# A change to a kernel

A Trainium2 kernel in raw Bass. Each change is traced through the code before it is run; then its result is given, and at the end why.

## The inputs

From the reference program:

~~~python
D_MODEL = 1024
BATCH = 1
SEQ = 256
DEPTH = 2
HEAD_DIM = 64
N_HEADS_A = 4
N_HEADS_B = 4
N_HEADS_C = 4
N_HEADS_D = 4
N_KV_D = 2
DIFF_DIM = HEAD_DIM // 2
IDX_HEADS = 8
IDX_DIM = 64
TOPK_MAX = 256
WINDOW = 128
BLOCK = 128
D_FF = 4 * D_MODEL
D_PLE = 256
ROPE_THETA = 10000.0
EPS = 1e-6
NEG_INF = -1e30
MIX_WIDTH = (N_HEADS_A + N_HEADS_B + N_HEADS_C + N_HEADS_D) * HEAD_DIM
SPLIT_WIDTHS = (
    N_HEADS_A * HEAD_DIM, N_HEADS_A * HEAD_DIM, N_HEADS_A * HEAD_DIM,
    IDX_HEADS * IDX_DIM, IDX_DIM, IDX_HEADS,
    N_HEADS_B * HEAD_DIM, N_HEADS_B * HEAD_DIM, N_HEADS_B * HEAD_DIM,
    N_HEADS_B,
    N_HEADS_C * HEAD_DIM, N_HEADS_C * HEAD_DIM, N_HEADS_C * HEAD_DIM,
    N_HEADS_D * HEAD_DIM, N_KV_D * HEAD_DIM, N_KV_D * HEAD_DIM,
)
D_IN = sum(SPLIT_WIDTHS)
ATTN_GROUPS = ((128, 1), (512, 4), (2048, 16))
N_GROUPS = len(ATTN_GROUPS)
HEADS_PER_GROUP = 6
N_ATTN_HEADS = N_GROUPS * HEADS_PER_GROUP
ATTN_WIDTH = N_ATTN_HEADS * HEAD_DIM
def setup_inputs(seed=0):
    out = dict(first_inputs(seed))
    for name, value in second_inputs(seed + 1).items():
        if name != "x":
            out[name + "_2"] = value
    return out
def setup_inputs(seed=0):
    import zlib
    import numpy as np
    out = dict(_drawn_inputs(seed))
    spreads = {}
    factors = {'lambda_q2': 5.467,
     'diff_subln': 2.851,
     'norm_pre_mlp': 2.765,
     'norm_post_mlp': 2.983,
     'rel_bias_2': 8.0,
     'b_in_2': 8.0,
     'sinks': 4.735}
    for name, (base, spread) in spreads.items():
        noise = np.random.default_rng([zlib.crc32(name.encode()), seed]).standard_normal(out[name].shape)
        drawn = base * np.exp(spread * noise) if base else spread * noise
        out[name] = __import__('jax').numpy.asarray(drawn.astype(out[name].dtype))
    for name, factor in factors.items():
        out[name] = (out[name] * factor).astype(out[name].dtype)
    return out
~~~

## The kernel

This version passes the check below. Parts that the changes do not touch are left out, as marked.

~~~python
import math
from contextlib import ExitStack
import numpy as np
import concourse.bass as bass
from concourse import mybir
F32 = mybir.dt.float32
F32R = mybir.dt.float32r
BF16 = mybir.dt.bfloat16
I32 = mybir.dt.int32
ALU = mybir.AluOpType
ACT = mybir.ActivationFunctionType
AX = mybir.AxisListType
P = 128
DM = 1024
S = 256
TILES = S // P
DEPTH = 2
KB = DM // P
COLS = 512
UK = 4
UNIT = UK * COLS
RAW = 4
PARTS = 2
HD = 64
EPS = 1e-6
LN_EPS = 1e-5
NEG = -1e30
# ... lines 28 to 30 left out
A_Q, A_K, A_V, A_IQ, A_IK, A_IW = 0, 256, 512, 768, 1280, 1344
B_Q, B_K, B_V, B_F = 1352, 1608, 1864, 2120
C_Q, C_K, C_V = 2124, 2380, 2636
D_Q, D_K, D_V = 2892, 3148, 3276
D_IN = 3404
# ... lines 36 to 41 left out
ATTN_W = 1152
HG = 6
GROUPS = ((128, 1), (512, 4), (2048, 16))
RQ0 = 3 * ATTN_W
SEG1 = 7
LAST2 = RQ0 - 6 * COLS
IN2 = 11648
RH, RDV = 4, 512
YA_W = 384
# ... lines 51 to 53 left out
V_RET, V_GATE, V_AP, V_RP, V_OUT, V_FFN, UNITS2 = 14, 30, 46, 48, 56, 60, 104
T_QK, T_JOB, T_MIX, T_N2, T_P, T_MLP, T_PX, TS1 = 4, 11, 30, 34, 38, 40, 56, 60
T2_QK, T2_JOB, T2_YA, T2_RET, T2_YB, T2_M, T2_FX, T2_FFN, TS2 = 4, 13, 31, 34, 42, 50, 54, 58, 80
# ... lines 57 to 70 stand in the diff
    if t <= T2_QK:
        return t
    return t - (T2_YA - T2_QK) - (0 if t <= T2_RET else T2_YB - T2_RET)
class Tally:
    def __init__(self, sem, per, credit=0, step=1):
        self.sem, self.per, self.credit, self.step = sem, per, credit, step
    def at(self, blk, layer, k):
        base = self.credit + (DEPTH * self.per[0] if blk else 0)
        return layer * (self.per[blk] * self.step) + (k + base) * self.step
def constants():
    i = np.arange(P)
    c = {}
    ident = np.eye(P, dtype=np.float32)
    tri = (np.arange(S)[:, None] <= np.arange(S)[None, :]).astype(np.float32)
# ... lines 85 to 91 stand in the diff
                             np.where(i[None] > i[:, None], 0.0, NEG)], 1).astype(np.float32)
# ... lines 93 to 100 left out
    c["c_rot"] = np.ascontiguousarray(np.stack([tile_rows(np.cos(ang)), tile_rows(np.sin(ang))], 1)).astype(np.float32)
# ... lines 102 to 109 left out
    ok = np.concatenate([np.tile((dist >= 0) & (d <= w) & (d % s == 0), (HG, 1)) for w, s in GROUPS])
    c["c_onehot"] = onehot
    c["c_ok"] = np.stack([ok.astype(np.float32), np.where(ok, 0.0, NEG).astype(np.float32)], 1)
    lam0 = np.array([0.8 - 0.6 * math.exp(-0.3 * n) for n in range(DEPTH)])
# ... lines 114 to 120 stand in the diff
        def psum(name, shape):
            return ctx.enter_context(nc.psum_tensor(name, shape, F32))
        def sem(name):
            return ctx.enter_context(nc.semaphore(name))
# ... lines 125 to 128 left out
        XH = sb("XH", [P, KB, S], F32R)
        XL = sb("XL", [P, KB, S], F32R)
        MH = sb("MH", [P, UK, S], F32R)
        ML = sb("ML", [P, UK, S], F32R)
        YH = sb("YH", [P, KB, S], F32R)
        YL = sb("YL", [P, KB, S], F32R)
        gains = sb("gains", [P, 2, DM])
        arena = sb("arena", [P, 17100])
        def room(lo, *dims):
            n = int(np.prod(dims))
            ap = arena[:, lo:lo + n]
            if len(dims) == 1:
                return ap
            names = "abcd"[:len(dims)]
            kw = {names[i]: dims[i] for i in range(1, len(dims))}
            return ap.rearrange(f"p ({' '.join(names)}) -> p {' '.join(names)}", **kw)
        Z = room(0, TILES, D_IN)
        DUP = room(6808, TILES, 384)
        QT = room(7576, 21, S)
        PR = room(12952, 2, 4, S)
        PT = room(15000, 2, TILES, 512)
# ... lines 150 to 156 left out
        TMP = room(2048, TILES, COLS)
# ... lines 158 to 173 stand in the diff
        TMP2 = room(12288, TILES, COLS)
        H2 = room(0, TILES, 256)
        swap = sb("swap", [P, 2, COLS])
        BIN = swap[:]
# ... lines 178 to 188 stand in the diff
        freq = sb("freq", [P, 96])
# ... lines 190 to 199 left out
        mx, nm, ls = (sb(n, [P, 12, 4]) for n in ("mx", "nm", "ls"))
        rl, es, ds_ = (sb(n, [P, 12, 4]) for n in ("rl", "es", "ds_"))
# ... lines 202 to 207 left out
        G = psum("G", [P, 4, 512])
        T = psum("T", [P, 2, 512])
        A = psum("A", [P, 2, 512])
# ... lines 211 to 214 left out
        s_used = Tally(sem("s_used"), (UNITS1, UNITS2), credit=PARTS)
        s_half = Tally(sem("s_half"), (2, 2))
        s_evac = Tally(sem("s_evac"), (CH1, 29), credit=2)
        s_t = Tally(sem("s_t"), (TS1, TS2))
        s_thi = Tally(sem("s_thi"), (TS1 - 26, TS2 - 35))
        s_tfree = Tally(sem("s_tfree"), (TS1, TS2), credit=2)
        s_x = Tally(sem("s_x"), (3, 2), credit=1)
# ... lines 222 to 237 left out
        s_log = Tally(sem("s_log"), (len(JOBS1), len(JOBS2)))
        s_nm = Tally(sem("s_nm"), (len(JOBS1), len(JOBS2)))
        s_exp = Tally(sem("s_exp"), (len(JOBS1), len(JOBS2)), credit=2)
        s_pv = Tally(sem("s_pv"), (len(JOBS1), len(JOBS2)))
        s_o = Tally(sem("s_o"), (len(JOBS1), len(JOBS2)), credit=2)
# ... lines 243 to 245 left out
        s_gain = Tally(sem("s_gain"), (2, 4), step=16)
        s_p = Tally(sem("s_p"), (1, 0), step=16)
        s_pp = Tally(sem("s_pp"), (2, 0), credit=2)
# ... lines 249 to 255 stand in the diff
        s_ro = Tally(sem("s_ro"), (0, RH))
# ... lines 257 to 263 left out
        s_const3 = sem("s_const3")
# ... lines 265 to 268 left out
        s_sin = sem("s_sin")
# ... lines 270 to 279 stand in the diff
                sp.wait_ge(s_lo.sem, s_lo.at(blk, L, u - RAW + 1))
                dst = raw[:, slot, 0:kb * cols].rearrange("p (k n) -> p k n", n=cols)
                return sp.dma_start(dst, src).then_inc(s_raw[slot].sem, 16)
# ... lines 283 to 285 left out
            def const(dst, src, sem_=s_const):
                sp.dma_start(dst, src).then_inc(sem_, 16)
# ... lines 288 to 335 left out
            with sp.Fori(0, DEPTH) as L:
# ... lines 337 to 349 left out
                    w_in_chunks(i, 0, 0, 0)
# ... lines 351 to 376 stand in the diff
# ... lines 377 to 419 left out
        def size(blk, c):
# ... lines 421 to 424 left out
            if c in (V_AP, V_AP + 1):
# ... lines 426 to 434 stand in the diff
# ... lines 435 to 445 left out
        def pair(n):
            return A[:, :, :] if n == 2 else G[:, 2 * n:2 * n + 2, :]
        @block.tensor
        def _(pe):
# ... lines 450 to 467 left out
            def bank_pair(n, cols=COLS):
                return lambda m: pair(n)[:, m, 0:cols]
            def chunk(blk, L, i, c, group, cols=COLS, hx=XH, lx=XL):
                for k in range(2):
                    unit(blk, L, i, c + k, hx, lx, UK * k, UK, cols, bank_pair(group, cols), k == 0, k == 1)
            def transposes(blk, L, i, t, blocks):
                pe.wait_ge(s_tfree.sem, s_tfree.at(blk, L, 2 * i + t - 1))
                for n, src in enumerate(blocks):
                    tr = nc.tensor.transpose(T[:, t % 2, n * P:(n + 1) * P], src, ident[:])
                tr.then_inc(s_t.sem, 1)
            def both(src, blocks):
                return [src[:, m, b * P:(b + 1) * P] for b in blocks for m in range(TILES)]
            def first_chunk(blk, L, c, t, xh, x, group=0):
                for k, (ready, n) in enumerate(((s_xh, xh), (s_x, x))):
                    pe.wait_ge(ready.sem, ready.at(blk, L, n))
                    turn(blk, L, 0, t + 2 * k, X[:, :, k * COLS:(k + 1) * COLS], UK)
# ... lines 484 to 493 stand in the diff
            def job_outputs(blk, L, q, jobs, t0):
                kind, m, x = jobs[q]
                pe.wait_ge(s_tfree.sem, s_tfree.at(blk, L, t0 + job_end(jobs, q)))
# ... lines 497 to 521 stand in the diff
            pe.wait_ge(s_xin, 64)
            pe.wait_ge(s_bvec, 1)
            def logits1(L, q):
                kind, m, x = JOBS1[q]
# ... lines 526 to 529 left out
                if kind in "CD":
# ... lines 531 to 537 stand in the diff
                    dst = logit(q, u)
                    if kind == "C":
                        qb, kb = 13 + u // 2, 15 + u // 2
                        part = slice(32 * (2 * x + u % 2), 32 * (2 * x + u % 2) + 32)
# ... lines 542 to 555 left out
# ... lines 556 to 574 stand in the diff
                    if beside:
                        beside(q, False)
                    if q < len(jobs):
                        logits(L, q)
                    if beside:
                        beside(q, True)
                    if 1 <= q <= len(jobs):
                        job_turn(blk, L, q - 1, jobs, t0, probs)
                    if q >= 2:
                        job_outputs(blk, L, q - 2, jobs, t0)
# ... lines 585 to 680 left out
            with pe.Fori(0, DEPTH) as L:
                def w_in_chunk(i, c, u):
                    pe.wait_ge(s_evac.sem, s_evac.at(1, L, 2 * i + c - 1))
                    chunk(1, L, i, u, c % 2)
                first_chunk(1, L, 0, 0, 0, 0)
                with pe.Fori(0, 2) as i:
                    for c in range(1, 3):
# ... lines 688 to 703 stand in the diff
                            o = A[:, h % 2, 0:S] if kt == 0 else A[:, h % 2, S:S + P]
                            mm = nc.tensor.matmul(o, QTR[:, 8 + 2 * h + b, kt * P:(kt + 1) * P],
                                                  QTR[:, 2 * h + b, kt * P:S], start=b == 0, stop=b == 1)
                    mm.then_inc(s_sc.sem, 1)
                def outputs(h):
                    v = lambda kt: VR[:, kt, h * RDV:(h + 1) * RDV]
# ... lines 710 to 723 stand in the diff
# ... lines 724 to 782 left out
        def _(act):
            def act_(out_, in_, func, **kw):
                return nc.scalar.activation(out_, in_, func, **kw)
            def hi(blk, L, i, c):
                n, slot = size(blk, c), c % RAW
                act.wait_ge(s_raw[slot].sem, landed(blk, L, i, c))
                act.wait_ge(s_used.sem, s_used.at(blk, L, 4 * i + c - 1))
                act_(whi[:, c % PARTS, 0:n], raw[:, slot, 0:n], ACT.Copy).then_inc(s_hi.sem, 1)
            def his(blk, L, i, *cs):
                for c in cs:
                    hi(blk, L, i, c)
# ... lines 794 to 805 left out
            def turn_copy(blk, L, t, n, dst):
                for b in range(0, n, 2):
# ... lines 808 to 810 left out
                    act_(dst[:, b:b + k, :], T[:, tt % 2, 0:k * S].rearrange("p (k s) -> p k s", s=S),
                         ACT.Copy).then_inc(s_tfree.sem, 1)
            def root(blk, L, k, norm, n):
                act.wait_ge(s_ms.sem, s_ms.at(blk, L, k))
                act_(stat[:, 1, norm, 0:n], stat[:, 0, norm, 0:n], ACT.Sqrt).then_inc(s_sd.sem, 1)
            def exps(blk, L, q, jobs, probs):
# ... lines 817 to 840 stand in the diff
                const(subln, a["diff_subln"].rearrange("l n -> (l n)").partition_broadcast(P))
            act.sem_inc(s_exp.sem, s_exp.credit)
            act.wait_ge(s_tab, 1)
            act_(lsum, lsum, ACT.Exp).then_inc(s_le, 1)
# ... lines 845 to 847 left out
# ... lines 848 to 856 stand in the diff
                hi(0, L, 0, 0)
                turn_hi(0, L, 0, 2, UK, XH[:, UK:KB], gain=prec[:, 0, UK:KB])
                hi(0, L, 0, 1)
                act.wait_ge(s_x.sem, s_x.at(0, L, 0))
# ... lines 861 to 864 left out
                def project(i, c, cols=COLS):
                    act.wait_ge(s_used.sem, s_used.at(0, L, 4 * i + 2 * c + 2))
                    for m in range(TILES):
                        dst = Z[:, m, c * COLS:c * COLS + cols] if isinstance(i, int) else \
                            Z[:, m, bass.ds(i * 1024 + c * COLS, cols)]
                        src = pair(2 if c == CH1 - 1 else c % 2)[:, m, 0:cols]
                        ins = act_(dst, src, ACT.Copy, scale=stat[:, 2, 0, m:m + 1])
                    ins.then_inc(s_evac.sem, 1)
# ... lines 873 to 934 left out
                def inner(i, j, used, bank=0):
                    act.wait_ge(s_used.sem, s_used.at(0, L, 4 * i + used))
                    for m in range(TILES):
                        ins = act_(H[:, m, :], pair(bank)[:, m, :], ACT.Relu, scale=stat[:, 2, 3, m:m + 1])
# ... lines 939 to 945 stand in the diff
# ... lines 946 to 969 left out
            with act.Fori(0, DEPTH) as L:
# ... lines 971 to 974 left out
# ... lines 975 to 988 stand in the diff
                    act.wait_ge(s_evac.sem, s_evac.at(1, L, c + 1))
                    act_(dst, src, func).then_inc(s_sz.sem, 1)
# ... lines 991 to 1031 left out
                root(1, L, 6, 3, 2)
# ... lines 1033 to 1039 stand in the diff
                tt(lamv[:, n * 128:n * 128 + 64], lamv[:, n * 128:n * 128 + 64], lamv[:, n * 128 + 64:n * 128 + 128], ALU.mult)
            pool.drain()
            half = 16
# ... lines 1043 to 1068 left out
            with pool.Fori(0, DEPTH) as L:
# ... lines 1070 to 1077 left out
                ts(cur[:, 8:12], cur[:, 4:8], 1.0 / SCALE["D"], None, ALU.mult).then_inc(s_cur.sem, 1)
# ... lines 1079 to 1089 left out
                pool.wait_ge(s_evac.sem, s_evac.at(0, L, CH1))
                rope(pool, nc.gpsimd, RTP, D_K, 2, HD, 0)
                pool.drain()
                for kv in range(2):
                    for r in range(2):
# ... lines 1095 to 1100 stand in the diff
            def lo(blk, L, i, c):
                n, slot = size(blk, c), c % RAW
                dve.wait_ge(s_hi.sem, s_hi.at(blk, L, 4 * i + c + 1))
                tt(wlo[:, c % PARTS, 0:n], raw[:, slot, 0:n], whi[:, c % PARTS, 0:n].bitcast(F32),
                   ALU.subtract).then_inc(s_lo.sem, 1)
            def los(blk, L, i, *cs):
                for c in cs:
                    lo(blk, L, i, c)
# ... lines 1109 to 1129 left out
            def prep(blk, L, q, jobs):
# ... lines 1131 to 1141 stand in the diff
                if kind == "D":
# ... lines 1143 to 1145 left out
                if kind == "D":
# ... lines 1147 to 1155 stand in the diff
                    nc.vector.tensor_copy(dst[:, q % 2, kt, 0:w], T[:, t % 2, 0:w]).then_inc(s_tfree.sem, 1)
# ... lines 1157 to 1168 stand in the diff
                nc.vector.reciprocal(rl[:, q, :], ls[:, q, :])
                dve.drain()
                src = A[:, q % 2, 0:4 * HD].rearrange("p (u d) -> p u d", d=HD)
# ... lines 1172 to 1184 left out
            def run_jobs(blk, L, jobs, t0, dst, beside=None):
                for q in range(len(jobs) + 2):
                    if q < len(jobs):
                        prep(blk, L, q, jobs)
                    if 1 <= q <= len(jobs):
                        copy_turned(blk, L, q - 1, jobs, t0, dst)
                    if q >= 2:
                        outputs(blk, L, q - 2, jobs)
                    if beside:
                        beside(q)
# ... lines 1195 to 1211 left out
                stt(out=sind[:], in0=turns, scalar=-c, in1=sind[:], op0=ALU.mult, op1=ALU.add)
# ... lines 1213 to 1230 stand in the diff
            dve.drain()
            dve.sem_inc(s_xh.sem, 1)
            dve.sem_inc(s_x.sem, 1)
# ... lines 1234 to 1246 left out
            with dve.Fori(0, DEPTH) as L:
# ... lines 1248 to 1252 left out
                invert(0, L, 1, 0, 2).then_inc(s_rs.sem, 1)
# ... lines 1254 to 1260 stand in the diff
                for r in range(2):
# ... lines 1262 to 1306 left out
                    ts(LF[:, 4], LF[:, 3], -1.0 / SCALE["B"], None, ALU.mult).then_inc(s_lf.sem, 1)
# ... lines 1308 to 1318 left out
                def beside(q):
                    if q == 0:
                        lo(0, L, 0, 13)
                    elif q == 3:
                        dve.wait_ge(s_evac.sem, s_evac.at(0, L, CH1))
                        rope(dve, nc.vector, RT, D_Q, 4, HD, 0).then_inc(s_rope.sem, 1)
                    if q in (0, 1, 4, 5):
                        pick(1, TOPK // 4)
                    if q == 5:
                        mask(1)
                    elif q in (6, 7):
                        lo(0, L, 0, 8 + q)
# ... lines 1331 to 1405 left out
            with dve.Fori(0, DEPTH) as L:
                turn_lo(1, L, 0, 0, KB, XH, XL)
                los(1, L, 0, 0, 1)
# ... lines 1409 to 1433 stand in the diff
                    cos, sin = (rot[:, n].unsqueeze(2).to_broadcast([P, TILES, 2, P]) for n in range(2))
                    u = RTR[:]
                    tt(u[:, 0], x2, sin, ALU.mult)
                    tt(u[:, 1], x1, sin, ALU.mult)
                    dve.drain()
                    tt(x1, x1, cos, ALU.mult)
                    tt(x2, x2, cos, ALU.mult)
                    dve.drain()
# ... lines 1442 to 1460 stand in the diff
# ... lines 1461 to 1586 left out
~~~

## The check

Each version is built for the chip and then run in the instruction-level simulator with its race detector on. The run must end, and the outputs must be finite and agree with the reference within bounds. A version can fail by a data race, a semaphore race, a deadlock, NaN or inf, wrong values, a read of memory that it has not written, or a refusal by the build. The simulator fills memory that was never written with NaN and refuses most reads of bytes that still belong to an earlier tile.

## Change 1, to the kernel above

~~~diff
--- before.py
+++ after.py
@@ -57,14 +57,17 @@
 JOBS1 = [("B", 0, 0), ("A", 0, 0), ("B", 1, 0), ("C", 0, 0), ("C", 1, 0), ("C", 0, 1), ("C", 1, 1),
          ("A", 1, 0), ("D", 0, 0), ("D", 1, 0)]
 Q_TURN_C, Q_TURN_D = 1, 5
-JOBS2 = [("E", m, h) for h in range(HG) for m in range(TILES)]
+JOBS2 = [("E", m, pair) for pair in range(HG // 2) for m in range(TILES)]
+ATT_UNITS = 8
 MIXCOL = {"A": 0, "B": 256, "C": 512, "D": 768}
 SCALE = {"A": HD ** -0.5, "B": HD ** -0.5, "C": (HD // 2) ** -0.5, "D": HD ** -0.5, "E": HD ** -0.5}
 def job_banks(jobs, q):
-    between = 2 * (q >= Q_TURN_C) + 2 * (q >= Q_TURN_D) if jobs is JOBS1 else 0
+    if jobs is JOBS2:
+        return sum(2 * (m + 1) for _, m, _ in jobs[:q])
+    between = 2 * (q >= Q_TURN_C) + 2 * (q >= Q_TURN_D)
     return sum(m + 1 for _, m, _ in jobs[:q]) + between
 def job_end(jobs, q):
-    return job_banks(jobs, q) + jobs[q][1] + 1
+    return job_banks(jobs, q) + (2 if jobs is JOBS2 else 1) * (jobs[q][1] + 1)
 def split_no(blk, t):
     if blk == 0:
         return t if t <= T_QK else t - (T_MIX - T_QK)
@@ -85,7 +88,6 @@
     causal = np.where(np.arange(S)[None, :] <= np.arange(S)[:, None], 0.0, NEG).astype(np.float32)
     tile_rows = lambda a: np.ascontiguousarray(a.reshape(TILES, P, -1).transpose(1, 0, 2))
     c["c_ident"] = ident
-    c["c_flip"] = np.ascontiguousarray(ident[::-1])
     c["c_tri"] = tile_rows(tri)
     c["c_causal"] = tile_rows(causal)
     c["c_masks"] = np.stack([np.where(i[None] <= i[:, None], 0.0, NEG),
@@ -114,7 +116,7 @@
     c["c_lam"] = np.concatenate([lam0, 1.0 - lam0]).astype(np.float32)
     return c
 def program(nc, a, out):
-    bias_rows = nc.dram_tensor("bias_rows", (2, 18, 512), F32R, kind="Internal").ap()
+    bias_rows = nc.dram_tensor("bias_rows", (18, P, 512), F32, kind="Internal").ap()
     with ExitStack() as ctx:
         def sb(name, shape, dt=F32):
             return ctx.enter_context(nc.sbuf_tensor(name, shape, dt))
@@ -158,16 +160,18 @@
         PP = room(4096, TILES, DM)
         SG = room(8192, TILES, COLS)
         PB = room(14400, TILES, D_PLE)
-        Z2 = room(0, TILES, RQ0)
+        ZQK = room(0, TILES, 2 * ATTN_W)
+        ZV = room(4608, TILES, ATTN_W)
         QT2 = room(6912, 18, S)
-        PR2 = room(11520, 2, 3, S)
-        PT2 = room(13056, 2, TILES, 384)
+        PR2 = room(11520, 2, 3, P), room(12288, 2, 3, S)
+        PT2 = room(13824, 2, 1, 384), room(14592, 2, TILES, 384)
+        YA = room(16128, TILES, YA_W)
         BR = YH, YL
         QK = room(0, TILES, 2048)
         VR = room(4096, TILES, 2048)
         QTR = room(8192, 16, S)
         SCT = room(12288, RH, 384)
-        RTR = room(13056, 2, TILES, 2, P)
+        RTR = gains[:].rearrange("p a b -> p (a b)")[:, 0:1024].rearrange("p (a m h d) -> p a m h d", a=2, m=TILES, h=2)
         GZ = room(8192, TILES, COLS)
         SZ = room(9216, TILES, COLS)
         M = room(10240, TILES, DM)
@@ -178,11 +182,12 @@
         tri = swap[:, 0].rearrange("p (m s) -> p m s", m=TILES)
         causal = swap[:, 1].rearrange("p (m s) -> p m s", m=TILES)
         ident = sb("ident", [P, P])
-        flip = sb("flip", [P, P], F32R)
         identb = sb("identb", [P, P], BF16)
         maskb = sb("maskb", [P, 2, P], BF16)
         amask = sb("amask", [P, TILES, S], BF16)
         decay = sb("decay", [P, RH, 2, P])
+        rowsb = decay[0:18].rearrange("p a b c -> p (a b c)")[:, 0:512]
+        rowsb_of = lambda g: decay[HG * g:HG * g + HG].rearrange("p a b c -> p (a b c)")[:, 0:512]
         rot = sb("rot", [P, 2, TILES, P])
         cosd = sb("cosd", [P, TILES, 96])
         sind = sb("sind", [P, TILES, 96])
@@ -249,7 +254,7 @@
         s_sg = Tally(sem("s_sg"), (4, 0))
         s_sgf = Tally(sem("s_sgf"), (2, 0), credit=1)
         s_bin = [Tally(sem(f"s_bin{n}"), (0, n0), step=16) for n, n0 in ((0, 12), (1, 11))]
-        s_br = [Tally(sem(f"s_br{n}"), (0, 6), step=32) for n in (0, 1)]
+        s_br = [Tally(sem(f"s_br{n}"), (0, 2 - n), step=16) for n in (0, 1)]
         s_rot = Tally(sem("s_rot"), (0, 4))
         s_sc = Tally(sem("s_sc"), (0, RH))
         s_sd2 = Tally(sem("s_sd2"), (0, RH))
@@ -270,10 +275,13 @@
         s_bmm = sem("s_bmm")
         s_bvec = sem("s_bvec")
         s_brow = sem("s_brow")
+        s_dec = sem("s_dec")
+        s_seen = sem("s_seen")
+        s_tile = sem("s_tile")
         s_le = sem("s_le")
         s_out = sem("s_out")
         block = ctx.enter_context(nc.Block())
-        N_CONST, N_CONST2 = 7, 5
+        N_CONST, N_CONST2 = 7, 4
         @block.sync
         def _(sp):
             def unit(blk, L, u, src, kb, cols, slot):
@@ -351,26 +359,16 @@
                 for k in range(2):
                     unit(1, L, 12 + k, rows(w, L, 512 * k, UK, 6 * COLS, LAST2), UK, LAST2, k)
                 bias_in(6, 6 * COLS, LAST2, 0)
-                sp.wait_ge(s_x.sem, s_x.at(1, L, 0))
-                for n, name in enumerate(("ln1_g_2", "ln1_b_2")):
-                    sp.dma_start(gains[:, n:n + 1, :], a[name][bass.ds(L, 1), :].partition_broadcast(P)).then_inc(
-                        s_gain.sem, 16)
                 w_in_chunks(0, V_RET, 7, RQ0, 1)
-                sp.wait_ge(s_brow, 32)
-                sp.wait_ge(s_t.sem, s_t.at(1, L, T2_QK))
-                for q, (_, m, h) in enumerate(JOBS2):
-                    if q >= 2:
-                        sp.wait_ge(s_log.sem, s_log.at(1, L, q - 1))
-                    n = (m + 1) * P
-                    for part in range(2):
-                        src = bass.AP(bias_rows.tensor, (18 * part + h) * 512 + (1 - m) * P,
-                                      [[1, P], [HG * 512, 3], [1, n]]).bitcast(F32)
-                        sp.dma_start(BR[part][:, 3 * (q % 2):3 * (q % 2) + 3, 0:n].bitcast(F32), src).then_inc(s_br[q % 2].sem, 16)
                 with sp.Fori(0, 3) as i:
                     w_in_chunks(i, V_RET + 2, 8, RQ0 + COLS)
                 w_in_chunks(0, V_RET + 14, 14, RQ0 + 7 * COLS, 1)
                 with sp.Fori(0, 4) as i:
                     w_in_chunks(i, V_GATE, 15, RQ0 + 8 * COLS)
+                sp.wait_ge(s_rot.sem, s_rot.at(1, L, 4))
+                for n, name in enumerate(("ln1_g_2", "ln1_b_2")):
+                    sp.dma_start(gains[:, n:n + 1, :], a[name][bass.ds(L, 1), :].partition_broadcast(P)).then_inc(
+                        s_gain.sem, 16)
                 for n in range(2):
                     unit(1, L, V_AP + n, rows(a["w_attn_proj_2"], L, 0, 3, n * COLS, COLS), 3, COLS, (V_AP + n) % RAW)
                 for n in range(8):
@@ -426,9 +424,13 @@
                 return 3 * COLS
             small_unit = c >= UNITS2 - 2 or (c >= V_FFN + 4 and c % RAW < 2)
             return 2 * COLS if small_unit else UNIT
-        def logit_set(q):
-            g = G[:, 2 * (q % 2):2 * (q % 2) + 2, :]
-            return g.rearrange("p b (u s) -> p (b u) s", s=S)
+        def logit_set(q, x):
+            m = JOBS2[q][1]
+            n = (m + 1) * P
+            g = G[:, 2 * x:2 * x + 2, :].rearrange("p b s -> p (b s)")
+            return g[:, 0:3 * n].rearrange("p (g s) -> p g s", g=3)
+        def heads_out(q):
+            return T[:, (T2_JOB + job_end(JOBS2, q)) % 2, 0:P]
         def logit(q, u):
             return G[:, 2 * (q % 2) + u % 2, u // 2 * S:(u // 2 + 1) * S]
         def rope(eng, engine, scratch, col, heads, d, tab):
@@ -484,10 +486,10 @@
                 for k in range(2):
                     pe.wait_ge(s_tfree.sem, s_tfree.at(blk, L, t + 2 + 2 * k))
                     unit(blk, L, 0, c + k, XH, XL, UK * k, UK, COLS, bank_pair(group), k == 0, k == 1)
-            def second_chunk(blk, L, c, between):
-                unit(blk, L, 0, c, XH, XL, 0, UK, COLS, bank_pair(0), True, False)
+            def second_chunk(blk, L, c, between, group=0):
+                unit(blk, L, 0, c, XH, XL, 0, UK, COLS, bank_pair(group), True, False)
                 between()
-                unit(blk, L, 0, c + 1, XH, XL, UK, UK, COLS, bank_pair(0), False, True)
+                unit(blk, L, 0, c + 1, XH, XL, UK, UK, COLS, bank_pair(group), False, True)
             def turn(blk, L, i, t, src, nblocks, per=2):
                 for b in range(0, nblocks, per):
                     transposes(blk, L, i, t + b // per, both(src, range(b, min(b + per, nblocks))))
@@ -497,25 +499,36 @@
                 if jobs is JOBS1 and q == 0:
                     pe.wait_ge(s_evac.sem, s_evac.at(0, L, CH1))
                 pe.wait_ge(s_o.sem, s_o.at(blk, L, q - 1))
-                for u in range(3 if kind == "E" else 4):
+                if kind == "E":
+                    for h in range(2):
+                        for g in range(3):
+                            for kt in range(m + 1):
+                                mm = nc.tensor.matmul(heads_out(q)[:, h * HD:(h + 1) * HD],
+                                                      PT2[m][:, h, kt, g * P:(g + 1) * P],
+                                                      ZV[:, kt, (g * HG + 2 * x + h) * HD:][:, 0:HD],
+                                                      start=g == 0 and kt == 0, stop=g == 2 and kt == m)
+                    mm.then_inc(s_pv.sem, 1)
+                    return
+                for u in range(4):
                     for kt in range(m + 1):
-                        if kind == "E":
-                            v = Z2[:, kt, 2 * ATTN_W + (u * HG + x) * HD:][:, 0:HD]
-                            mm = nc.tensor.matmul(A[:, q % 2, 0:HD], PT2[:, q % 2, kt, u * P:(u + 1) * P], v,
-                                                  start=(u == 0 and kt == 0), stop=(u == 2 and kt == m))
-                        else:
-                            col = {"A": A_V + u * HD, "B": B_V + u * HD, "D": D_V + u // 2 * HD,
-                                   "C": C_V + (2 * (u // 2) + x) * HD}[kind]
-                            mm = nc.tensor.matmul(A[:, q % 2, u * HD:(u + 1) * HD], PT[:, q % 2, kt, u * P:(u + 1) * P],
-                                                  Z[:, kt, col:col + HD], start=kt == 0, stop=kt == m)
+                        col = {"A": A_V + u * HD, "B": B_V + u * HD, "D": D_V + u // 2 * HD,
+                               "C": C_V + (2 * (u // 2) + x) * HD}[kind]
+                        mm = nc.tensor.matmul(A[:, q % 2, u * HD:(u + 1) * HD], PT[:, q % 2, kt, u * P:(u + 1) * P],
+                                              Z[:, kt, col:col + HD], start=kt == 0, stop=kt == m)
                 mm.then_inc(s_pv.sem, 1)
             def job_turn(blk, L, q, jobs, t0, probs):
                 kind, m, _ = jobs[q]
                 pe.wait_ge(s_exp.sem, s_exp.at(blk, L, q + 1))
                 for kt in range(m + 1):
                     t = t0 + job_banks(jobs, q) + kt
-                    transposes(blk, L, 0, t, [probs[:, q % 2, u, kt * P:(kt + 1) * P]
-                                              for u in range(3 if kind == "E" else 4)])
+                    transposes(blk, L, 0, t, [probs[:, q % 2, u, kt * P:(kt + 1) * P] for u in range(4)])
+            def pair_turn(L, q, kt):
+                m = JOBS2[q][1]
+                pe.wait_ge(s_exp.sem, s_exp.at(1, L, q + 1))
+                pe.wait_ge(s_o.sem, s_o.at(1, L, q))
+                for h in range(2):
+                    t = T2_JOB + job_banks(JOBS2, q) + 2 * kt + h
+                    transposes(1, L, 0, t, [PR2[m][:, h, g, kt * P:(kt + 1) * P] for g in range(3)])
             pe.wait_ge(s_bconst, 48)
             nc.tensor.matmul(T[0:18, 0, :], arena[0:32, 256:274], arena[0:32, 512:1024], start=True, stop=True).then_inc(s_bmm, 1)
             pe.sem_inc(s_used.sem, s_used.credit)
@@ -531,7 +544,7 @@
                     q0 = Q_TURN_C if kind == "C" else Q_TURN_D
                     pe.wait_ge(s_tfree.sem, s_tfree.at(0, L, T_JOB + job_banks(JOBS1, q0)))
                 if kind == "B":
-                    pe.wait_ge(s_const3, 64)
+                    pe.wait_ge(s_const3, 48)
                     pe.wait_ge(s_lf.sem, s_lf.at(0, L, 3))
                 pe.wait_ge(s_exp.sem, s_exp.at(0, L, q - 1))
                 for u in range(4):
@@ -556,19 +569,15 @@
                     mm = nc.tensor.matmul(dst[:, m * P:n], identb[:], maskb[:, 0], start=False, stop=True)
                 mm.then_inc(s_log.sem, 1)
             def logits2(L, q):
-                _, m, h = JOBS2[q]
+                _, m, j = JOBS2[q]
                 n = (m + 1) * P
-                part = slice(HD * (h % 2), HD * (h % 2) + HD)
-                pe.wait_ge(s_exp.sem, s_exp.at(1, L, q - 1))
-                pe.wait_ge(s_br[q % 2].sem, s_br[q % 2].at(1, L, q // 2 + 1))
-                dst = logit_set(q)
+                pe.wait_ge(s_nm.sem, s_nm.at(1, L, q))
                 for g in range(3):
-                    b = 3 * g + h // 2
-                    nc.tensor.matmul(dst[:, g, 0:n], QT2[part, b, m * P:(m + 1) * P], QT2[part, 9 + b, 0:n],
-                                     start=True, stop=False)
-                    for b_part in range(2):
-                        mm = nc.tensor.matmul(dst[:, g, 0:n], flip[:], BR[b_part][:, 3 * (q % 2) + g, 0:n],
-                                              start=False, stop=b_part == 1)
+                    for h in range(2):
+                        part = slice(HD * h, HD * (h + 1))
+                        b = 3 * g + j
+                        mm = nc.tensor.matmul(logit_set(q, h)[:, g, :], QT2[part, b, m * P:(m + 1) * P],
+                                              QT2[part, 9 + b, 0:n], start=True, stop=True)
                 mm.then_inc(s_log.sem, 1)
             def run_jobs(blk, L, jobs, t0, logits, probs, beside=None):
                 for q in range(len(jobs) + 2):
@@ -688,16 +697,29 @@
                         w_in_chunk(i, c, 2 * c)
                 w_in_chunk(0, 5, 10)
                 pe.wait_ge(s_evac.sem, s_evac.at(1, L, 5))
-                turn(1, L, 0, T2_QK, Z2, 18)
-                chunk(1, L, 0, 12, 2, LAST2)
-                def v_there(q, logits_made):
-                    if q == 2 and logits_made:
-                        pe.wait_ge(s_evac.sem, s_evac.at(1, L, SEG1))
-                pe.wait_ge(s_tfree.sem, s_tfree.at(1, L, T2_JOB))
-                pe.wait_ge(s_evac.sem, s_evac.at(1, L, 6))
-                run_jobs(1, L, JOBS2, T2_JOB, logits2, PR2, v_there)
-                pe.wait_ge(s_o.sem, s_o.at(1, L, len(JOBS2)))
-                turn(1, L, 0, T2_YA, Z2, 3, per=1)
+                turn(1, L, 0, T2_QK, ZQK, 18)
+                chunk(1, L, 0, 12, 0, LAST2)
+                def ya_turn(L):
+                    pe.wait_ge(s_o.sem, s_o.at(1, L, len(JOBS2)))
+                    turn(1, L, 0, T2_YA, YA, 3, per=1)
+                def ret_unit(u):
+                    if u == 0:
+                        pe.wait_ge(s_tfree.sem, s_tfree.at(1, L, T2_JOB))
+                    elif u % 2 == 0:
+                        pe.wait_ge(s_evac.sem, s_evac.at(1, L, SEG1 + u // 2))
+                    unit(1, L, 0, V_RET + u, XH, XL, UK * (u % 2), UK, COLS, bank_pair(2), u % 2 == 0, u % 2 == 1)
+                ret_unit(0)
+                pe.wait_ge(s_evac.sem, s_evac.at(1, L, SEG1))
+                for q in range(len(JOBS2) + 2):
+                    if q >= 2:
+                        job_outputs(1, L, q - 2, JOBS2, T2_JOB)
+                    if q < len(JOBS2):
+                        logits2(L, q)
+                    if 1 <= q <= len(JOBS2):
+                        for kt in range(JOBS2[q - 1][1] + 1):
+                            pair_turn(L, q - 1, kt)
+                    if q + 1 < ATT_UNITS:
+                        ret_unit(q + 1)
                 def scores(h):
                     for kt in range(TILES):
                         for b in range(2):
@@ -710,14 +732,13 @@
                     nc.tensor.matmul(A[:, 0], SCT[:, h, 0:P], v(0), start=True, stop=True)
                     nc.tensor.matmul(A[:, 1], SCT[:, h, P:S], v(0), start=True, stop=False)
                     nc.tensor.matmul(A[:, 1], SCT[:, h, S:S + P], v(1), start=False, stop=True).then_inc(s_ro.sem, 1)
-                with pe.Fori(0, 2) as i:
-                    for c in range(2):
-                        w_in_chunk(i, SEG1 + c, V_RET + 2 * c)
-                w_in_chunk(0, 11, V_RET + 8)
+                second_chunk(1, L, V_RET + 8, lambda: ya_turn(L), 1)
+                pe.wait_ge(s_tfree.sem, s_tfree.at(1, L, T2_RET))
                 pe.wait_ge(s_rot.sem, s_rot.at(1, L, 4))
                 turn(1, L, 0, T2_RET, QK, 16)
                 w_in_chunk(0, 12, V_RET + 10)
                 pe.wait_ge(s_tfree.sem, s_tfree.at(1, L, T2_YB))
+                pe.wait_ge(s_evac.sem, s_evac.at(1, L, 11))
                 scores(0)
                 scores(1)
                 w_in_chunk(0, 13, V_RET + 12)
@@ -817,24 +838,32 @@
                 kind, m, _ = jobs[q]
                 n = (m + 1) * P
                 act.wait_ge(s_nm.sem, s_nm.at(blk, L, q + 1))
-                src = logit_set(q)
-                if kind == "E":
-                    act_(probs[:, q % 2, :, 0:n], src[:, 0:3, 0:n], ACT.Exp, bias=nm[:, q, 0:1], scale=SCALE[kind],
-                         accum_out=ls[:, q, 0:1]).then_inc(s_exp.sem, 1)
-                    return
                 if kind == "D":
                     act_(es[:, q, :], ds_[:, q, :], ACT.Exp)
                 for u in range(4):
                     ins = act_(probs[:, q % 2, u, 0:n], logit(q, u)[:, 0:n], ACT.Exp, bias=nm[:, q, u:u + 1],
                                scale=SCALE[kind], accum_out=ls[:, q, u:u + 1])
                 ins.then_inc(s_exp.sem, 1)
+            def pair_exps(L, q):
+                m = JOBS2[q][1]
+                act.wait_ge(s_nm.sem, s_nm.at(1, L, q + 1))
+                for h in range(2):
+                    ins = act_(PR2[m][:, h], PR2[m][:, h], ACT.Exp, bias=nm[:, q, h:h + 1], scale=SCALE["E"],
+                               accum_out=ls[:, q, h:h + 1])
+                ins.then_inc(s_exp.sem, 1)
+            def pair_copies(L, q):
+                m = JOBS2[q][1]
+                for kt in range(m + 1):
+                    for h in range(2):
+                        t = T2_JOB + job_banks(JOBS2, q) + 2 * kt + h
+                        act.wait_ge(s_t.sem, s_t.at(1, L, t + 1))
+                        act_(PT2[m][:, h, kt], T[:, t % 2, 0:384], ACT.Copy).then_inc(s_tfree.sem, 1)
             def const(dst, src, sem_=s_const2):
                 act.dma_start(dst, src).then_inc(sem_, 16)
             with nc.allow_non_contiguous_dma(reason="small parameters"):
                 const(arena[0:32, 256:274], a["rel_bias_2"], s_bconst)
                 const(arena[0:32, 512:1024], a["c_onehot"], s_bconst)
                 const(arena[0:18, 1024:2048].rearrange("p (a b) -> p a b", a=2), a["c_ok"], s_bconst)
-                const(arena[:, 2560:2688], a["c_flip"])
                 const(room(0, 2, P), a["c_masks"])
                 const(bforget, a["b_forget"].rearrange("l n -> (l n)").partition_broadcast(P))
                 const(sink, a["sinks"].rearrange("l n -> (l n)").partition_broadcast(P))
@@ -848,9 +877,8 @@
             act_(sind[:], sind[:], ACT.Sin).then_inc(s_sin, 1)
             act.wait_ge(s_xin, 64)
             act.wait_ge(s_bvec, 1)
-            for n in range(2):
-                act.dma_start(bias_rows[n].bitcast(F32), BR[n][0:18, 0:2, :].rearrange("p k s -> p (k s)").bitcast(
-                    F32)).then_inc(s_brow, 16)
+            for g in range(3):
+                act.dma_start(bias_rows[g::3], rowsb_of(g).unsqueeze(1).to_broadcast([HG, P, 512])).then_inc(s_brow, 16)
             with act.Fori(0, DEPTH) as L:
                 act.wait_ge(s_cur.sem, s_cur.at(0, L, 1))
                 turn_hi(0, L, 0, 0, UK, XH, gain=prec[:, 0])
@@ -939,7 +967,6 @@
                     ins.then_inc(s_act.sem, 1)
                 hi(0, L, 0, U_MLP + 2)
                 inner(0, 0, U_MLP + 2, 2)
-                act.wait_ge(s_brow, 32)
                 turn_hi(0, L, 0, T_P, 2, YH, per=1)
                 hi(0, L, 0, U_MLP + 3)
                 turn_hi(0, L, 0, T_MLP, UK, MH)
@@ -975,14 +1002,15 @@
                 his(1, L, 0, 10, 11, 12)
                 turn_copy(1, L, T2_QK, 18, QT2)
                 hi(1, L, 0, 13)
-                for q in range(len(JOBS2)):
-                    exps(1, L, q, JOBS2, PR2)
-                    if q in (2, 4):
-                        hi(1, L, 0, 13 + q // 2)
+                his(1, L, 0, V_RET, V_RET + 1)
+                for q in range(len(JOBS2) + 2):
+                    if 1 <= q <= len(JOBS2):
+                        pair_copies(L, q - 1)
+                    hi(1, L, 0, V_RET + 2 + q)
+                    if q < len(JOBS2):
+                        pair_exps(L, q)
+                hi(1, L, 0, V_RET + 10)
                 turn_hi(1, L, 0, T2_YA, 3, MH, per=1)
-                with act.Fori(0, 2) as i:
-                    his(1, L, i, V_RET + 2, V_RET + 3, V_RET + 4, V_RET + 5)
-                hi(1, L, 0, V_RET + 10)
                 turn_copy(1, L, T2_RET, 16, QTR)
                 his(1, L, 0, *range(V_RET + 11, V_GATE + 2))
                 def gate(c, func, dst, src):
@@ -1033,7 +1061,7 @@
         @block.gpsimd
         def _(pool):
             tt, ts = nc.gpsimd.tensor_tensor, nc.gpsimd.tensor_scalar
-            for dst, src in ((tri, "c_tri"), (causal, "c_causal"), (decay[:], "c_decay"), (rot[:], "c_rot")):
+            for dst, src in ((tri, "c_tri"), (causal, "c_causal"), (rot[:], "c_rot")):
                 pool.dma_start(dst, a[src]).then_inc(s_const3, 16)
             pool.wait_ge(s_const, 16 * N_CONST)
             for n in range(2):
@@ -1095,6 +1123,17 @@
                         ins = nc.gpsimd.tensor_copy(DUP[:, :, P + (2 * kv + r) * HD:P + (2 * kv + r + 1) * HD],
                                                     Z[:, :, D_K + kv * HD:D_K + (kv + 1) * HD])
                 ins.then_inc(s_prope.sem, 1)
+            pool.wait_ge(s_brow, 48)
+            pool.dma_start(decay[:], a["c_decay"]).then_inc(s_dec, 16)
+            with pool.Fori(0, DEPTH) as L:
+                def bias_tiles(j, free):
+                    pool.wait_ge(*free)
+                    pool.sem_inc(s_tile, 1)
+                    src = bass.AP(bias_rows.tensor, 6 * j * P * 512 + P - 1, [[511, P], [P * 512, 6], [1, S]])
+                    pool.dma_start(BR[j % 2][:, 0:6, :].bitcast(F32), src).then_inc(s_br[j % 2].sem, 16)
+                bias_tiles(0, (s_t.sem, s_t.at(1, L, T2_QK)))
+                bias_tiles(1, (s_t.sem, s_t.at(1, L, T2_QK)))
+                bias_tiles(2, (s_nm.sem, s_nm.at(1, L, 2)))
         @block.vector
         def _(dve):
             tt, ts, stt = nc.vector.tensor_tensor, nc.vector.tensor_scalar, nc.vector.scalar_tensor_tensor
@@ -1131,11 +1170,6 @@
                 kind, m, _ = jobs[q]
                 n = (m + 1) * P
                 dve.wait_ge(s_log.sem, s_log.at(blk, L, q + 1))
-                if kind == "E":
-                    nc.vector.tensor_reduce(mx[:, q, 0:1], logit_set(q)[:, 0:3, 0:n], AX.XY, ALU.max)
-                    dve.drain()
-                    ts(nm[:, q, 0:1], mx[:, q, 0:1], -SCALE[kind], None, ALU.mult).then_inc(s_nm.sem, 1)
-                    return
                 g = G[:, 2 * (q % 2):2 * (q % 2) + 2, :].rearrange("p b (h s) -> p h b s", s=S)
                 nc.vector.tensor_reduce(mx[:, q, :].rearrange("p (h b) -> p h b", b=2), g[:, :, :, 0:n], AX.X, ALU.max)
                 dve.drain()
@@ -1147,9 +1181,29 @@
                     dve.drain()
                     ins = tt(ds_[:, q, :], cur[:, 4:8], nm[:, q, :], ALU.add)
                 ins.then_inc(s_nm.sem, 1)
+            def pair_prep(L, q):
+                _, m, j = JOBS2[q]
+                if m == 0:
+                    dve.wait_ge(s_br[j % 2].sem, s_br[j % 2].at(1, L, j // 2 + 1))
+                dve.wait_ge(s_log.sem, s_log.at(1, L, q + 1))
+                dve.sem_inc(s_seen, 1)
+                for h in range(2):
+                    bias = BR[j % 2][:, 3 * h:3 * h + 3, P * (1 - m):S].bitcast(F32)
+                    nc.vector.tensor_tensor_reduce(PR2[m][:, h], logit_set(q, h), bias, 1.0, 2 * NEG, ALU.add, ALU.max,
+                                                   mx[:, q, h:h + 1])
+                dve.drain()
+                ts(nm[:, q, 0:2], mx[:, q, 0:2], -SCALE["E"], None, ALU.mult).then_inc(s_nm.sem, 1)
+            def pair_outputs(L, q):
+                _, m, j = JOBS2[q]
+                dve.wait_ge(s_pv.sem, s_pv.at(1, L, q + 1))
+                nc.vector.reciprocal(rl[:, q, 0:2], ls[:, q, 0:2])
+                dve.drain()
+                tt(YA[:, m, 2 * j * HD:2 * (j + 1) * HD].rearrange("p (h d) -> p h d", h=2),
+                   heads_out(q).rearrange("p (h d) -> p h d", h=2),
+                   rl[:, q, 0:2].unsqueeze(2).to_broadcast([P, 2, HD]), ALU.mult).then_inc(s_o.sem, 1)
             def copy_turned(blk, L, q, jobs, t0, dst):
                 kind, m, _ = jobs[q]
-                w = (3 if kind == "E" else 4) * P
+                w = 4 * P
                 for kt in range(m + 1):
                     t = t0 + job_banks(jobs, q) + kt
                     dve.wait_ge(s_t.sem, s_t.at(blk, L, t + 1))
@@ -1157,12 +1211,6 @@
             def outputs(blk, L, q, jobs):
                 kind, m, x = jobs[q]
                 dve.wait_ge(s_pv.sem, s_pv.at(blk, L, q + 1))
-                if kind == "E":
-                    nc.vector.reciprocal(rl[:, q, 0:1], ls[:, q, 0:1])
-                    dve.drain()
-                    ts(Z2[:, m, x * HD:(x + 1) * HD], A[:, q % 2, 0:HD], rl[:, q, 0:1], None,
-                       ALU.mult).then_inc(s_o.sem, 1)
-                    return
                 if kind == "D":
                     tt(ls[:, q, :], ls[:, q, :], es[:, q, :], ALU.add)
                     dve.drain()
@@ -1213,18 +1261,11 @@
             dve.drain()
             ts(sind[:], sind[:], 3.1415925, -3.1415925, ALU.min, ALU.max).then_inc(s_ang, 1)
             dve.wait_ge(s_const2, 16 * N_CONST2)
-            nc.vector.tensor_copy(flip[:], arena[:, 2560:2688])
             ok = arena[0:18, 1024:2048].rearrange("p (a b) -> p a b", a=2)
-            rowsb = arena[0:18, 2048:2560]
             dve.wait_ge(s_bmm, 1)
             tt(rowsb, T[0:18, 0, :], ok[:, 0], ALU.mult)
             dve.drain()
-            tt(rowsb, rowsb, ok[:, 1], ALU.add)
-            dve.drain()
-            parts = [b[0:18, 0:2, :].rearrange("p k s -> p (k s)") for b in BR]
-            nc.vector.tensor_copy(parts[0], rowsb)
-            dve.drain()
-            tt(parts[1], rowsb, parts[0].bitcast(F32), ALU.subtract).then_inc(s_bvec, 1)
+            tt(rowsb, rowsb, ok[:, 1], ALU.add).then_inc(s_bvec, 1)
             nc.vector.tensor_copy(maskb[:], room(0, 2, P))
             dve.wait_ge(s_xin, 64)
             nc.vector.tensor_copy(identb[:], ident[:])
@@ -1254,7 +1295,7 @@
                 los(0, L, 0, *range(2, 8))
                 dve.wait_ge(s_evac.sem, s_evac.at(0, L, 3))
                 dve.wait_ge(s_rot0, 1)
-                dve.wait_ge(s_const3, 64)
+                dve.wait_ge(s_const3, 48)
                 rope(dve, nc.vector, RT, A_IQ, 9, HD, 0)
                 ts(IW[:], Z[:, :, A_IW:A_IW + IDX_HEADS], IDX_HEADS ** -0.5 * HD ** -0.5, None, ALU.mult)
                 dve.drain()
@@ -1409,25 +1450,23 @@
                 def project(i, c, dst, cols=COLS):
                     dve.wait_ge(s_used.sem, s_used.at(1, L, 4 * i + 2 * c + 2))
                     dve.wait_ge(s_bin[c % 2].sem, s_bin[c % 2].at(1, L, i + c // 2 + 1))
-                    bank = 2 if c == SEG1 - 1 else c % 2
+                    bank = 2 if SEG1 <= c < SEG1 + ATT_UNITS // 2 else c % 2
                     tt(dst, pair(bank)[:, :, 0:cols], BIN[:, c % 2, 0:cols].unsqueeze(1).to_broadcast([P, TILES, cols]),
                        ALU.add).then_inc(s_evac.sem, 1)
                 with dve.Fori(0, 2) as i:
                     for c in range(2):
                         los(1, L, i, 2 * c + 2, 2 * c + 3)
-                        project(i, c, Z2[:, :, bass.ds(i * 1024 + c * COLS, COLS)])
+                        project(i, c, ZQK[:, :, bass.ds(i * 1024 + c * COLS, COLS)])
                 los(1, L, 0, 10, 11)
-                project(0, 4, Z2[:, :, 4 * COLS:5 * COLS])
+                dve.wait_ge(s_used.sem, s_used.at(1, L, 10))
+                dve.wait_ge(s_bin[0].sem, s_bin[0].at(1, L, 3))
+                half = BIN[:, 0, :].unsqueeze(1).to_broadcast([P, TILES, COLS])
+                tt(ZQK[:, :, 2048:2304], pair(0)[:, :, 0:256], half[:, :, 0:256], ALU.add)
+                tt(ZV[:, :, 0:256], pair(0)[:, :, 256:512], half[:, :, 256:512], ALU.add).then_inc(s_evac.sem, 1)
                 lo(1, L, 0, 12)
-                project(0, 5, Z2[:, :, 5 * COLS:6 * COLS])
+                project(0, 5, ZV[:, :, 256:768])
                 lo(1, L, 0, 13)
-                def beside(q):
-                    if q == 1:
-                        project(0, 6, Z2[:, :, 6 * COLS:6 * COLS + LAST2], LAST2)
-                    elif q in (3, 5):
-                        lo(1, L, 0, 14 + q // 5)
-                run_jobs(1, L, JOBS2, T2_JOB, PT2, beside)
-                turn_lo(1, L, 0, T2_YA, 3, MH, ML, per=1)
+                project(0, 6, ZV[:, :, 768:1152], LAST2)
                 def rotate(i, c):
                     x = QK[:, :, bass.ds(i * 1024 + c * COLS, COLS)].rearrange("p m (h e d) -> p m h e d", e=2, d=P)
                     x1, x2 = x[:, :, :, 0], x[:, :, :, 1]
@@ -1442,19 +1481,32 @@
                     tt(x1, x1, u[:, 0], ALU.subtract)
                     ins = tt(x2, x2, u[:, 1], ALU.add)
                     return ins
-                with dve.Fori(0, 2) as i:
-                    for c in range(2):
-                        los(1, L, i, V_RET + 2 + 2 * c, V_RET + 3 + 2 * c)
-                        project(i, SEG1 + c, QK[:, :, bass.ds(i * 1024 + c * COLS, COLS)])
+                los(1, L, 0, V_RET, V_RET + 1)
+                dve.wait_ge(s_dec, 16)
+                for q in range(len(JOBS2) + 2):
+                    c = q // 2
+                    if q >= 2:
+                        pair_outputs(L, q - 2)
+                    if q % 2:
+                        project(0, SEG1 + c, QK[:, :, c * COLS:(c + 1) * COLS])
+                    if q < len(JOBS2):
+                        pair_prep(L, q)
+                    lo(1, L, 0, V_RET + 2 + q)
+                    if q % 2:
                         dve.drain()
-                        rotate(i, c).then_inc(s_rot.sem, 1)
+                        rotate(0, c).then_inc(s_rot.sem, 1)
+                lo(1, L, 0, V_RET + 10)
+                turn_lo(1, L, 0, T2_YA, 3, MH, ML, per=1)
                 def decayed(h):
                     dve.wait_ge(s_sc.sem, s_sc.at(1, L, h + 1))
                     tt(SCT[:, h, 0:S], A[:, h % 2, 0:S], decay[:, h].rearrange("p a b -> p (a b)"), ALU.mult)
                     tt(SCT[:, h, S:S + P], A[:, h % 2, S:S + P], decay[:, h, 0], ALU.mult).then_inc(s_sd2.sem, 1)
                 for c in range(11, 15):
-                    los(1, L, 0, 2 * c + 2, 2 * c + 3)
+                    if c > 11:
+                        los(1, L, 0, 2 * c + 2, 2 * c + 3)
                     project(0, c, VR[:, :, (c - 11) * COLS:(c - 10) * COLS])
+                    if c == 11:
+                        lo(1, L, 0, V_RET + 11)
                     if c in (12, 13):
                         decayed(2 * (c - 12))
                         decayed(2 * (c - 12) + 1)
~~~

### Trace

1. Hunks in order.
 - `JOBS2` becomes 6 jobs (3 pairs by 2 tiles). `job_banks` and `job_end` count 2(m+1) T slots per job.
 - `c_flip` and `flip` go. `bias_rows` becomes (18, P, 512) F32.
 - `Z2` splits into `ZQK` and `ZV`. `PR2` and `PT2` are chosen by m, `YA` is new, `RTR` moves into `gains`, and `rowsb` lies in `decay`.
 - `s_br` gets per-layer counts 2 and 1 at step 16. `s_dec`, `s_seen` and `s_tile` are new. `N_CONST2` is 4.
 - SP loses the bias loads, and its ln1 `gains` load now waits for `s_rot` 4.
 - PE: `logits2`, `pair_turn`, heads in T, and `ret_unit` in A during attention.
 - ACT: `pair_exps`, `pair_copies`, the replicated store. Pool: decay load and bias tiles.
 - DVE: `pair_prep`, `pair_outputs`, interleaved projection and rotation.

2. Arena extents. `ZQK` is 0..4608, `ZV` 4608..6912, `QT2` 6912..11520. `PR2` is 11520..12288 and 12288..13824; `PT2` is 13824..14592 and 14592..16128; `YA` is 16128..16896. The arena has 17100, so these are disjoint and fit. `RTR` needs 2·2·2·128 = 1024 of the 2048 in `gains`.

3. Are the projected columns right? Chunk 4 holds columns 2048..2560. Its first 256 end `ZQK` at 2304 and the rest start `ZV`. Chunk 5 gives `ZV` 256:768 and chunk 6 gives 768:1152. Increments stay one per chunk. Banks: chunk 6 now goes to `chunk(1, L, 0, 12, 0, LAST2)`, pair 0, and `project` with c=6 takes c%2=0. They match.

4. Does the bias row arrive with the right indices? `rowsb` partition 6g+h goes to `bias_rows[g::3]`, row 3h+g. A tile for pair j starts at row 6j, so slot k = 3·(local h)+g, which `3 * h:3 * h + 3` reads. Partition p reads element 127+511p+s, which is replica p at 127−p+s. The old flip gave (1−m)·128+127−p+s; the new slice `P * (1 - m):S` adds the same shift. The largest index is 127+255=382, inside 512, so every byte read was stored.

5. Order of that store. DVE's last add increments `s_bvec`; ACT waits for it and issues three DMAs; Pool waits for `s_brow` 48, the full count, then overwrites `decay` and later reads `bias_rows`. DVE waits for `s_dec` 16 before `decayed`. `s_const3` has three DMAs left, and both printed waits say 48. The printed `s_const2` loads are masks, forget, sinks and subln: 4, as `N_CONST2` says. Waits in unprinted lines cannot be checked.

6. Can `BR` be overwritten early? j=0 and j=1 wait for `s_t` at `T2_QK`, the same wait the old loads had. j=2 refills YH after `s_nm` 2, when jobs 0 and 1 have read it. DVE waits for s_br[0] at 16 on q=0 and 32 on q=4, and s_br[1] at 16 on q=2; layer 1 adds 32 and 16. The j=2 DMA starts only after DVE passed the first wait, so no two DMAs share an open count.

7. Logits. For m=1, `logit_set` has g=0,1 in one bank and g=2 in the next; for m=0 it uses 384 columns of one bank. No matmul crosses a bank. Head 0 uses G banks 0,1 and head 1 banks 2,3, so the two row halves never write one bank, the collision the Trainium skill's PSUM page warns of. Each matmul has start=True and accumulates nothing, and the page says clearing bits leaves data. `logits2(q)` waits for `s_nm` q, so DVE has read the previous set. On q=0, `s_evac` 7 covers chunks 5 and 6.

8. `tensor_tensor_reduce` takes one PSUM and one SBUF input, which the PSUM page allows, and writes fp32 SBUF. Its maximum starts at 2·NEG, below any masked value. `dve.drain()` precedes the read of `mx`. The bias is added before the scale, as it was in PSUM. The scale argument is 1.0.

9. Buffer reuse by m. `pair_prep(2)` writes `PR2[0]` after `s_log` 3; PE issued `pair_turn(0)` in trip 1, before those logits, and matmuls finish in program order. ACT copies job 2 into `PT2[0]` in its trip 3 after PE's trip-3 transposes; PE's outputs of job 0 stood in trip 2. Both close.

10. T banks. `job_end` is 2, 6, 8, 12, 14, 18, so `heads_out` is always bank (13+even)%2 = 1. `job_outputs` first waits for `s_tfree` through its own job, so both banks are copied out. Does the next transpose destroy the heads? `pair_turn(q-1)` waits for `s_o` q−1, meaning outputs 0..q−2 were read. The last is protected by `s_o` 6 in `ya_turn`. Total slots are 18 = T2_YA − T2_JOB. The two head groups in the bank run one after the other.

11. Deadlock, by trips. PE before the loop does unit 14, then waits for `s_evac` 7, which comes from DVE. Trip 0: logits 0, unit 15, whose hi and lo were made before the loops. Trip 1: DVE projects chunk 7 (used 16, units 14 and 15) before `pair_prep(1)`; PE turns job 0 and runs unit 16 after `s_evac` 8. Trip 3: outputs 1 need ACT's copies of trip 2; DVE projects chunk 8 after unit 17 from PE trip 2. Trip 6: unit 21. Trip 7: outputs 5, and chunk 10 needs used 22, met. ACT's hi(16+q) needs units through 14+q, issued in PE trip q−1. No cycle.

12. After the loop, hi(24) needs unit 22, which `second_chunk` runs before `ya_turn`, so ACT then reaches the YA copies. Group 1 matches `project` c=11, bank 1; G was released by `s_nm` 6, implied by `s_exp` 6. hi(25) follows `T2_RET`, and lo(25) follows project 11. `scores` overwrite A after `s_evac` 11, the chunk 10 read.

13. Projection into QK at 0..4096 overlaps `ZQK`: used 16 follows its transposes on PE. VR overlaps `ZV` and `QT2`: used 24 follows outputs 5. SCT overlaps `PR2[1]`, also dead by then. A drain stands between each projection and its rotation.

14. `gains` as scratch: the new load waits for all four rotations. Earlier gain readers precede the x that feeds this layer's units; their lines are left out, but the old load waited only for `s_x`, an earlier point.

15. Weighing: no printed line gives a fault. The riskiest new access is `heads_out` in a transpose bank, closed by `pe.wait_ge(s_o.sem, s_o.at(1, L, q))` in `pair_turn`. Remaining doubt lies in unseen waits and arena users. The forecast is a pass.

Verdict before the run: it passes the check (chance of passing: 80 in 100).

### Result

The version passed the check. It also gave the right result on a Trainium2 chip.

## Why change 1 passed

A near version failed with a data race:

~~~text
PsumBankConflict: PSUM bank conflict (core 0): Activation READ(T) and the earlier PE WRITE(T) both use PSUM bank 4, partitions 0-31, and nothing orders them: the earlier instruction is PE instruction #3955 and engine Activation is only synchronized with PE instructions through #3949.
Prior Instruction I-3252 :  PE Matmult out=[dt.float32@T_set+448:[[1024, 128], [1, 64]]] in=[dt.float32@arena_set+5440:[[17100, 128], [1, 64]], dt.float32@arena_set+14464:[[17100, 128], [1, 128]]] start_tensor_calc=False stop_tensor_calc=True tile_size=(128, 128) tile_position=(0, 0)  update:S[s_pv]++1
[cut]
~~~

From that version to this one (the hunks that bear on the fault; 5 others are left out):

~~~diff
--- before.py
+++ after.py
@@ -431,5 +431,5 @@
             return g[:, 0:3 * n].rearrange("p (g s) -> p g s", g=3)
         def heads_out(q):
-            return T[:, q % 2, 3 * P:4 * P]
+            return T[:, (T2_JOB + job_end(JOBS2, q)) % 2, 0:P]
         def logit(q, u):
             return G[:, 2 * (q % 2) + u % 2, u // 2 * S:(u // 2 + 1) * S]
@@ -526,4 +526,5 @@
                 m = JOBS2[q][1]
                 pe.wait_ge(s_exp.sem, s_exp.at(1, L, q + 1))
+                pe.wait_ge(s_o.sem, s_o.at(1, L, q))
                 for h in range(2):
                     t = T2_JOB + job_banks(JOBS2, q) + 2 * kt + h
@@ -708,13 +712,11 @@
                 pe.wait_ge(s_evac.sem, s_evac.at(1, L, SEG1))
                 for q in range(len(JOBS2) + 2):
-                    turned = 1 <= q <= len(JOBS2)
-                    if turned:
-                        pair_turn(L, q - 1, 0)
+                    if q >= 2:
+                        job_outputs(1, L, q - 2, JOBS2, T2_JOB)
                     if q < len(JOBS2):
                         logits2(L, q)
-                    if turned and JOBS2[q - 1][1]:
-                        pair_turn(L, q - 1, 1)
-                    if q >= 2:
-                        job_outputs(1, L, q - 2, JOBS2, T2_JOB)
+                    if 1 <= q <= len(JOBS2):
+                        for kt in range(JOBS2[q - 1][1] + 1):
+                            pair_turn(L, q - 1, kt)
                     if q + 1 < ATT_UNITS:
                         ret_unit(q + 1)
@@ -1485,4 +1486,6 @@
                 for q in range(len(JOBS2) + 2):
                     c = q // 2
+                    if q >= 2:
+                        pair_outputs(L, q - 2)
                     if q % 2:
                         project(0, SEG1 + c, QK[:, :, c * COLS:(c + 1) * COLS])
@@ -1490,6 +1493,4 @@
                         pair_prep(L, q)
                     lo(1, L, 0, V_RET + 2 + q)
-                    if q >= 2:
-                        pair_outputs(L, q - 2)
                     if q % 2:
                         dve.drain()
~~~

The place most likely to break is the head outputs' new home in `T`, the banks of the transposes. In the near version `heads_out` was `T[:, q % 2, 3 * P:4 * P]`, and outputs came after all of a trip's transposes. In trip 2 slots 15 to 18 of job 1 were transposed, then job 0's outputs waited only until slots through 14 were copied.

The message fits: `T_set+448` is head 1 in bank 0, `arena_set+14464` is `PT2[0]` with h=1, g=2, and #3955 minus #3949 equals job 0's six matmuls. The ACT read is likely slot 18's copy in `pair_copies`; the message does not name it.

Here outputs of job q−2 come first, so the `s_tfree` wait through its own `job_end` covers every transpose issued so far. `pair_turn` then waits `pe.wait_ge(s_o.sem, s_o.at(1, L, q))`, so DVE has read the heads before either bank is rewritten.

`pair_outputs` had to move ahead of `lo`. Left behind it, `lo` would wait on ACT's `hi`, that on `pair_copies`, that on `pair_turn`, that on `s_o`: a cycle (not run).

The rule is the PSUM page's: guard by bank and quadrant, not address. Columns 384 to 511 beside 0 to 383 did not help. The message reports the same bank conflict.

The trace in hindsight. The forecast was right. Step 10 decided it: heads always in bank 1, `s_tfree` through the job's own slots before them, `s_o` before the next transposes. Steps 9 and 11 supply the trip order it needs. Recounted: job ends 2, 6, 8, 12, 14, 18; used 16 and 22; `hi(24)` after unit 22.

Step 11 found no cycle but did not name the order that prevents one, `pair_outputs` before `lo`. Step 14 rested on left-out gain readers, and step 5 admitted unseen `s_const3` waits; step 8 took the argument order of `tensor_tensor_reduce` without a rule. The pass settles these doubts in the simulator, and the chip gave the right result.

To carry over. When matmul outputs move into spare columns of a PSUM bank that other engines still copy from, check that every earlier transpose in that bank is copied out before the write and that the output is read before the next transpose. Then check that the added wait closes no cycle with the reader's program order.
